# A change to a kernel

A Trainium2 kernel in Tile for eight cores. Each change is traced through the code before it is run; then its result is given, and at the end why.

## The inputs

From the reference program:

~~~python
D_MODEL = 1024
BATCH = 1
SEQ = 1024
DEPTH = 1
HEAD_DIM = 64
RET_HEADS = 8
DSA_HEADS = 8
RET_WIDTH = RET_HEADS * HEAD_DIM
DSA_WIDTH = DSA_HEADS * HEAD_DIM
MIX_WIDTH = RET_WIDTH + DSA_WIDTH
IDX_HEADS = 8
IDX_DIM = 64
TOPK_MAX = 256
RET_CHUNK = 128
Q_BLOCK = 128
D_FF = 2816
CONV_WIDTH = 3
ROPE_THETA = 10000.0
EPS = 1e-6
IN_SIZES = (RET_WIDTH, RET_WIDTH, RET_WIDTH, RET_WIDTH,
            DSA_WIDTH, HEAD_DIM, HEAD_DIM,
            IDX_HEADS * IDX_DIM, IDX_DIM, IDX_HEADS)
IN_WIDTH = 4 * RET_WIDTH + DSA_WIDTH + 2 * HEAD_DIM + IDX_HEADS * IDX_DIM + IDX_DIM + IDX_HEADS
kernel_name = "hymba_retention_dsa_convglu_sandwich"
_drawn_inputs = setup_float32
def setup_float32(seed: int = 0) -> dict:
    key = jax.random.key(0)
    ks = jax.random.split(key, 11)
    f32 = jnp.float32
    nrm = lambda k, shape, scale: jax.random.normal(k, shape, f32) * scale
    gain = lambda k: 1.0 + 0.02 * jax.random.normal(k, (DEPTH, D_MODEL), f32)
    return {
        "x": jax.random.normal(ks[0], (BATCH, SEQ, D_MODEL), f32),
        "mix_norm_pre": gain(ks[1]),
        "mix_norm_post": gain(ks[2]),
        "w_in": nrm(ks[3], (DEPTH, D_MODEL, IN_WIDTH), D_MODEL ** -0.5),
        "w_out": nrm(ks[4], (DEPTH, MIX_WIDTH, D_MODEL), MIX_WIDTH ** -0.5),
        "ffn_norm_pre": gain(ks[5]),
        "ffn_norm_post": gain(ks[6]),
        "w_up": nrm(ks[7], (DEPTH, D_MODEL, 2 * D_FF), D_MODEL ** -0.5),
        "conv_w": nrm(ks[8], (DEPTH, CONV_WIDTH, 2 * D_FF), CONV_WIDTH ** -0.5),
        "conv_b": nrm(ks[9], (DEPTH, 2 * D_FF), 0.01),
        "w_down": nrm(ks[10], (DEPTH, D_FF, D_MODEL), D_FF ** -0.5),
    }
def setup_float32(seed=0):
    import zlib
    import numpy as np
    out = dict(_drawn_inputs(seed))
    spreads = {}
    factors = {'mix_norm_post': 3.387, 'ffn_norm_pre': 3.242, 'ffn_norm_post': 4.76, 'conv_b': 6.842}
    for name, (base, spread) in spreads.items():
        noise = np.random.default_rng([zlib.crc32(name.encode()), seed]).standard_normal(out[name].shape)
        drawn = base * np.exp(spread * noise) if base else spread * noise
        out[name] = __import__('jax').numpy.asarray(drawn.astype(out[name].dtype))
    for name, factor in factors.items():
        out[name] = (out[name] * factor).astype(out[name].dtype)
    return out
def setup_inputs():
    return {k: jnp.asarray(v).astype(jnp.bfloat16) for k, v in setup_float32(0).items()}
~~~

## The kernel

This version passes the check below. Parts that the changes do not touch are left out, as marked.

~~~python
import contextlib
import numpy as np
import ml_dtypes
import concourse.bass as bass
from concourse import mybir
from concourse.replica_groups import PhysicalAddress, get_dma_mask_from_physical, logical_to_physical_core_id
BF = mybir.dt.bfloat16
F16 = mybir.dt.float16
F32 = mybir.dt.float32
ALU = mybir.AluOpType
ACT = mybir.ActivationFunctionType
PSUM = bass.MemoryType.PSUM
GROUP = [list(range(8))]
ROUNDS = 7
HALF = -512.0
NEG = -1e30
HIDDEN = -6e4
C_COS, C_SIN, C_POS, C_BRK, C_CAP, C_EI, C_GS, C_W = 0, 32, 64, 65, 67, 68, 84, 92
C_COC = C_W + 15 * ROUNDS
C_SIC, C_XI, C_KAP, C_UP, C_DN, C_MSK, C_END = C_COC + 32, C_COC + 64, C_COC + 72, C_COC + 80, C_COC + 84, C_COC + 88, C_COC + 95
UNITS = (((7, 0, 512, 0), (7, 512, 512, 512)), ((0, 0, 128, 0), (6, 0, 384, 128), (6, 384, 512, 512)),
         ((1, 0, 256, 0), (5, 0, 256, 256), (5, 256, 512, 512)), ((2, 0, 384, 0), (4, 0, 128, 384), (4, 128, 512, 512)),
         ((3, 0, 512, 0),))
SPANS = (((7, 0, 1024),), ((0, 0, 128), (6, 128, 896)), ((1, 0, 256), (5, 256, 768)), ((2, 0, 384), (4, 384, 640)), ((3, 0, 512),))
SLOT = {7: 0, 0: 1, 6: 2, 1: 3, 5: 4, 2: 5, 4: 6, 3: 7}
def input_shard_spec():
    return {"x": (None, ("core_a", "core_b", "hbm"), None)}
# ... lines 28 to 64 left out
def root_of(arm):
    first = arm.logical - arm.logical % 8
    phys = logical_to_physical_core_id(first, arm.node_id_4)
    return PhysicalAddress.from_phys(phys, node_id=arm.node_id_4)
def eight(src, dst):
    mask, n = get_dma_mask_from_physical(src, dst), 0
    for b in range(16):
        if mask >> b & 1:
            n += 1
            if n > 8:
                mask &= ~(1 << b)
    return mask
def kernel(tc, ins, outs):
    nc = tc.nc
    out = outs[0]
    PE, V, A, G, S = nc.tensor, nc.vector, nc.scalar, nc.gpsimd, nc.sync
# ... lines 81 to 83 left out
    def after(inst, earlier, cls=mybir.DependencyClass.Sync):
        tc.add_manual_dep(inst.ins, earlier.ins.name,
                          mybir.DependencyInfo(cls, mybir.DependencyReason.DATA), reason="bulk loads in turn")
    bulk_q = []
    def bulk(o, i, behind=None):
        d = S.dma_start(out=o, in_=i)
        if len(bulk_q) >= 3:
            after(d, bulk_q[-3])
        if behind is not None:
            after(d, behind)
        bulk_q.append(d)
        return d
    ORD = {mybir.EngineType.PE, mybir.EngineType.Activation, mybir.EngineType.DVE, mybir.EngineType.SP, mybir.EngineType.Pool}
    with contextlib.ExitStack() as es:
        cst = es.enter_context(tc.tile_pool(name="cst", bufs=1))
        wk = es.enter_context(tc.tile_pool(name="wk", bufs=1))
        at_cm = tc.tile_pool(name="at", bufs=1)
        at = at_cm.__enter__()
        ps_cm = tc.tile_pool(name="ps", bufs=1, space=PSUM)
# ... lines 103 to 105 left out
        def big():
            return ps.tile([128, 1024], F32, name="big", tag="big", bufs=2)
        def sm(dt=F32):
            return ps.tile([128, 512] if dt == F32 else [128, 1024], dt, name="sm", tag="sm", bufs=4)
        A.preload_act_table_set("natural_log_exp_and_others")
        xc = at.tile([128, 1024], BF, name="xc")
        S.dma_start(out=xc[:], in_=ins["x"][0])
        w_in = ins["w_in"][0].rearrange("(k p) c -> p k c", p=128)
        wi = wk.tile([128, 8, 3272], BF, name="wi", tag="wbig")
        bulk(wi[:, :, 3200:3272], w_in[:, :, 3200:3272])
        xb = wk.tile([128, 1024], BF, name="xb")
# ... lines 117 to 124 left out
        gb = cst.tile([128, 3, 1024], BF, name="gb")
        g8 = cst.tile([8, 128], BF, name="g8")
        A.dma_start(out=g8[:], in_=ins["mix_norm_pre"][0].rearrange("(k p) -> k p", p=128))
        idh = cst.tile([128, 128], F16, name="idh")
        A.dma_start(out=idh[:], in_=idh_d[:, :])
        tab = cst.tile([128, C_END], F32, name="tab")
        S.dma_start(out=tab[:], in_=tab_d[bass.ds(pid * 128, 128), :])
        pida = A.partition_id()
        for c0 in (2688, 2944):
            bulk(wi[:, :, c0:c0 + 256], w_in[:, :, c0:c0 + 256])
        eps6 = cst.tile([128, 3], F32, name="eps6")
# ... lines 136 to 138 left out
        fz = at.tile([128, 512], BF, name="fz")
        V.memset(fz[:], 0.0)
        iqT = at.tile([128, 8, 8, 16], F16, name="iqT", tag="iqs0")
        wg = at.tile([128, 1152], F16, name="wg", tag="wg")
        ev1 = at.tile([128, 8, 128], F16, name="ev1")
        V.memset(iqT[64:128], 0.0)
        V.memset(ev1[64:128], 0.0)
        V.memset(wg[:], 0.0)
        def warm(n, lhs, rhs):
            f = sm()
            for _ in range(n):
                PE.matmul(f[:], lhs, rhs, start=True, stop=True)
        def rstd(ss, n, k, name):
            t = wk.tile([128, k], F32, name=name + "a")
            A.activation(t[:], ss, ACT.Ln, scale=1.0 / n, bias=eps6[:, 0:1])
            r = wk.tile([128, k], F32, name=name + "r")
            last = A.activation(r[:], t[:], ACT.Exp, scale=-0.5)
            return r, last
        def root(r, a, b):
            A.activation(r, a, ACT.Ln, bias=b)
            return A.activation(r, r, ACT.Exp, scale=-0.5)
        def t4(src, k0):
            p = sm(F16)
            for k in range(4):
                PE.transpose(p[:, k * 128:(k + 1) * 128], src[:, (k0 + k) * 128:(k0 + k + 1) * 128], idh[:])
            return p[:, 0:512].rearrange("p (k r) -> p k r", k=4)
        warm(7, fz[:, 0:128], fz[:])
        junk = at.tile([128, 1024], BF, name="junk", tag="pr", bufs=2)
        ss0 = at.tile([128, 2], F32, name="ss0")
        r0 = wk.tile([128, 2], F32, name="r0")
        gT = at.tile([128, 8], F32, name="gT")
# ... lines 170 to 174 left out
        xs = at.tile([128, 1024], F16, name="xs", tag="t2b", bufs=2)
        hTc = at.tile([128, 8, 128], F16, name="hTc")
        for c in range(2):
            V.tensor_scalar(xs[:, c * 512:(c + 1) * 512], xc[:, c * 512:(c + 1) * 512], r0[:, 0:1], None, ALU.mult)
        def turn_c(c):
            V.tensor_tensor(hTc[:, 4 * c:4 * c + 4, :], pc_[c], gT[:, 4 * c:4 * c + 4].unsqueeze(2).to_broadcast([128, 4, 128]), ALU.mult)
# ... lines 181 to 184 left out
        iot = at.tile([128, 1024], F32, name="iot", tag="t4", bufs=3)
        G.iota(iot[:], [[1, 1024]], base=0, channel_multiplier=0, allow_small_or_imprecise_dtypes=True)
        iotp = at.tile([128, 128], F32, name="iotp")
        G.iota(iotp[:], [[1, 128]], base=0, channel_multiplier=-1, allow_small_or_imprecise_dtypes=True)
        maskb = at.tile([128, 1024], BF, name="maskb", tag="mb")
        c01 = cst.tile([128, 128], F16, name="c01")
        xs2 = at.tile([128, 1024], F16, name="xs2", tag="t2b", bufs=2)
        hTs = at.tile([128, 8, 128], F16, name="hTs")
# ... lines 193 to 195 left out
        warm(2, fz[:, 0:128], fz[:])
        def proj(dst, c0, n, h=None):
            h = hTs if h is None else h
            for k in range(8):
                PE.matmul(dst, h[:, k, :], wi[:, k, c0:c0 + n], start=(k == 0), stop=(k == 7))
        tabs = (tab[:, C_COS:C_COS + 32], tab[:, C_SIN:C_SIN + 32])
        tabc = (tab[:, C_COC:C_COC + 32], tab[:, C_SIC:C_SIC + 32])
        def rope_mul(E, src, H, name, tag, bufs, cs, between=lambda: None):
            t1 = at.tile([128, H, 2, 32], F32, name=name + "t1", tag=tag, bufs=bufs)
            t2 = at.tile([128, H, 2, 32], F32, name=name + "t2", tag=tag, bufs=bufs)
            for t, tb in ((t1, cs[0]), (t2, cs[1])):
                tb = tb.unsqueeze(1).unsqueeze(1) if len(tb.shape) == 2 else tb.unsqueeze(2)
                E.tensor_tensor(t[:], src, tb.to_broadcast([128, H, 2, 32]), ALU.mult)
                if t is t1:
                    between()
            return t1[:], t2[:]
        def rope_add(E, dst, t12, between=lambda: None):
            t1, t2 = t12
            E.tensor_tensor(dst[:, :, 0:32], t1[:, :, 0], t2[:, :, 1], ALU.subtract)
            between()
            E.tensor_tensor(dst[:, :, 32:64], t1[:, :, 1], t2[:, :, 0], ALU.add)
        def halves(p):
            return p.rearrange("p (h t d) -> p h t d", t=2, d=32)
        def heads(p):
            return p[:, 0:512].rearrange("p (h d) -> p h d", h=8)
# ... lines 221 to 225 left out
        ks2 = at.tile([128, 2, 64], F16, name="ks2")
        V.tensor_tensor(hTs[:, 4:8, :], ph[1], gT[:, 4:8].unsqueeze(2).to_broadcast([128, 4, 128]), ALU.mult)
        rope_add(V, ks2[:, 0:1], rope_mul(V, halves(pk[:, 0:64]), 1, "kr", "t2k", 3, tabc))
        pay = at.tile([128, 192], F16, name="pay")
        pay1 = at.tile([64, 128], F16, name="pay1")
        pq = [sm()]
        proj(pq[0][:, 0:256], 2688, 256)
        pkt = sm(F16)
        PE.transpose(pkt[0:64, 0:128], ks2[:, 0], idh[:])
        payw = A.copy(pay1[:], pkt[0:64, 0:128])
        ev = at.tile([128, 8, 192], F16, name="ev")
        with tc.collective(replica_groups=GROUP, shared_outs=[ev1[0:64]], sems=1) as cc:
            (recv,) = cc.sems
            inc = cc.remote_dma_broadcast_einops(ev1[0:64], pay1[:], remote_sem=recv, repeat="R p f -> S p R f")
            cc.wait_inc(recv, inc, acquire=[ev1[0:64]])
        rtab = []
        for w, col in ((0, C_XI), (1, C_KAP)):
            cs = []
            for a in range(2):
                t = at.tile([128, 8, 32], F32, name=f"rtab{w}{a}")
                G.tensor_tensor(t[:], tabc[a].unsqueeze(1).to_broadcast([128, 8, 32]),
                                tab[:, col:col + 8].unsqueeze(2).to_broadcast([128, 8, 32]), ALU.mult)
                cs.append(t[:])
            rtab.append(cs)
        rep = at.tile([128, 8, 8, 16], BF, name="rep")
        G.tensor_copy(rep[:], idh[:].rearrange("p (g i) -> p g i", g=8).unsqueeze(2).to_broadcast([128, 8, 8, 16]))
        bulk(wi[:, :, 2560:2688], w_in[:, :, 2560:2688], behind=payw)
        for i, c0 in enumerate((512, 768, 2048, 2304, 1024, 1280, 0, 256, 1536, 1792)):
            bulk(wi[:, :, c0:c0 + 256], w_in[:, :, c0:c0 + 256])
        wo = cst.tile([128, 8, 1024], BF, name="wo")
        w_out = ins["w_out"][0].rearrange("(k p) c -> p k c", p=128)
        for k in range(0, 8, 2):
            bulk(wo[:, k:k + 2], w_out[:, k:k + 2])
        for i, nm in ((1, "mix_norm_post"), (2, "ffn_norm_pre"), (3, "ffn_norm_post")):
            S.dma_start(out=gb[:, i - 1], in_=ins[nm][0:1, :].to_broadcast([128, 1024]))
        idb = cst.tile([128, 128], BF, name="idb")
        S.dma_start(out=idb[:], in_=idb_d[:, :])
        cA = cst.tile([88, 128], BF, name="cA")
        S.dma_start(out=cA[0:44, :], in_=ins["conv_b"][0].rearrange("(t p) -> t p", p=128))
        S.dma_start(out=cA[44:88, :], in_=ins["conv_w"][0, 2].rearrange("(t p) -> t p", p=128))
        cB = cst.tile([88, 128], BF, name="cB")
        S.dma_start(out=cB[:], in_=ins["conv_w"][0, 0:2].rearrange("j (t p) -> (j t) p", p=128))
        w_up = ins["w_up"][0].rearrange("(k p) c -> p k c", p=128)
        w_dn = ins["w_down"][0].rearrange("(k p) c -> p k c", p=128)
        NCH = 11
        wus = [None] * NCH
        def load_up(ci, pool, behind=None):
            tgu = pool.tile([128, 2, 8, 256], BF, name=f"wu{ci}", tag=f"wu{ci}")
            for gu in range(2):
                c0 = 2816 * gu + ci * 256
                bulk(tgu[:, gu], w_up[:, :, c0:c0 + 256], behind=behind)
            wus[ci] = tgu
        NRES = 4
        for ci in range(NRES - 2):
            load_up(ci, cst)
        CC = at.tile([128, ROUNDS, 5], F32, name="CC")
        G.memset(CC[:], 1.0)
        prev = at.tile([128, 4, 128], F16, name="prev")
        G.memset(prev[:], 0.0)
        dgm = at.tile([128, 7, 128], F16, name="dgm")
        G.tensor_tensor(dgm[:], idh[:].unsqueeze(1).to_broadcast([128, 7, 128]),
                        tab[:, C_MSK:C_MSK + 7].unsqueeze(2).to_broadcast([128, 7, 128]), ALU.mult)
        aqT = at.tile([128, 8, 8, 16], F16, name="aqT")
        G.memset(aqT[0:64], 0.0)
        def pe_t2(src, j0):
            p = sm(F16)
            for j in range(2):
                PE.transpose(p[:, j * 128:(j + 1) * 128], src[:, 2 * (j0 + j):2 * (j0 + j) + 2].rearrange("p a b -> p (a b)"), idh[:])
            return p[:, 0:256].rearrange("p (j r) -> p j r", j=2)
        def pe_t4(src):
            p = sm(F16)
            for j in range(4):
                PE.transpose(p[:, j * 128:(j + 1) * 128], src[:, 2 * j:2 * j + 2].rearrange("p a b -> p (a b)"), idh[:])
            return p[:, 0:512].rearrange("p (j r) -> p j r", j=4)
        piw = sm()
        proj(piw[:, 0:8], 3264, 8)
        pq.append(sm())
        proj(pq[1][:, 0:256], 2944, 256)
        iws = at.tile([128, 8], F32, name="iws")
        wmx = at.tile([128, 1], F32, name="wmx")
        def weights_max():
            V.tensor_reduce(wmx[:], iws[:], mybir.AxisListType.X, ALU.max, apply_absolute_value=True)
        def weights_scale():
            V.tensor_scalar(wmx[:], wmx[:], 128.0, 1e-20, ALU.mult, ALU.add)
            V.tensor_copy(gs[:], tab[:, C_GS:C_GS + 8])
            V.reciprocal(wmx[:], wmx[:])
        ei = tab[:, C_EI:C_EI + 16].unsqueeze(1).to_broadcast([128, 8, 16])
        gs = at.tile([128, 8], F16, name="gs")
        lw = at.tile([128, 8, 16], F16, name="lw", tag="t2k", bufs=3)
        iqs = at.tile([128, 8, 64], F16, name="iqs", tag="iqr")
        def half_mul(c, between=lambda: None):
            return rope_mul(V, halves(pq[c][:, 0:256]), 4, f"qr{c}", "t1k", 4, tabs, between)
        def half_add(c, t12):
            rope_add(V, iqs[:, 4 * c:4 * c + 4], t12, weights_max if c == 0 else lambda: None)
        def half_turn(c):
            p = sm(F16)
            for h in range(4):
                PE.transpose(p[0:64, h * 128:(h + 1) * 128], iqs[:, 4 * c + h], idh[:])
            (A.copy if c == 0 else V.tensor_copy)(iqT[0:64].rearrange("p g h i -> p h g i")[:, 4 * c:4 * c + 4],
                                                  p[0:64, 0:512].rearrange("p (h g i) -> p h g i", h=4, g=8))
        rqs = at.tile([128, 16, 64], F16, name="rqs")
        rv = at.tile([128, 8, 64], F16, name="rv")
        rg = at.tile([128, 512], F32, name="rg", tag="t2b", bufs=2)
        eg = at.tile([128, 512], F32, name="eg")
        spay = at.tile([128, 4, 64], BF, name="spay")
        sev = at.tile([128, 8, 4, 64], BF, name="sev")
        rT = at.tile([128, 2, 4, 128], F16, name="rT")
        sc0 = at.tile([128, 8, 128], F16, name="sc0", tag="iqs0")
        rosr = at.tile([128, 8, 64], F16, name="rosr")
        of = at.tile([128, 8, 64], F32, name="of", tag="t2b", bufs=2)
        st = {}
        def project(c0, h=hTc):
            p = sm()
            proj(p[:], c0, 512, h)
            return p
        def side(w, p):
            rf = at.tile([128, 512], F32, name="rf", tag="rf", bufs=2)
            A.copy(rf[:], p[:])
            rope_add(G, rqs[:, 8 * w:8 * w + 8], rope_mul(G, halves(rf[:]), 8, f"rr{w}", "t2k", 3, rtab[w]))
        def step_ak():
            p = sm()
            proj(p[:, 0:128], 2560, 128, hTc)
            rf = at.tile([128, 64], F32, name="rfk")
            A.copy(rf[:], p[:, 0:64])
            A.copy(pay[:, 128:192], p[:, 64:128])
            rope_add(G, ks2[:, 1:2], rope_mul(G, halves(rf[:]), 1, "akr", "t2k", 3, tabc))
        def step_akT(p):
            A.copy(pay[:, 0:128], p[:, 0:128])
            with tc.collective(replica_groups=GROUP, shared_outs=[ev[:]], sems=1) as cc:
                (recv,) = cc.sems
                inc = cc.remote_dma_broadcast_einops(ev[:], pay[:], remote_sem=recv, repeat="R p f -> S p R f")
                cc.wait_inc(recv, inc, acquire=[ev[:]])
        def step_k():
            pkk = project(512)
            side(1, pkk)
        def step_v():
            A.copy(rv[:], heads(project(1024)))
        def step_q():
            side(0, project(0))
        def step_aq():
            p = project(2048, hTs)
            rf = at.tile([128, 512], F32, name="rf", tag="rf", bufs=2)
            A.copy(rf[:], p[:])
            rope_add(G, aqs, rope_mul(G, halves(rf[:]), 8, "ar", "t2k", 3, tabs))
        def step_aqT(c):
            p = sm(F16)
            for h in range(4):
                PE.transpose(p[64:128, h * 128:(h + 1) * 128], aqs[:, 4 * c + h], idh[:])
            A.copy(aqT[64:128].rearrange("p g h i -> p h g i")[:, 4 * c:4 * c + 4],
                   p[64:128, 0:512].rearrange("p (h g i) -> p h g i", h=4, g=8))
        def step_logits():
            st["lp"] = [logits(0), logits(1)]
        def step_g():
            st["pg"] = project(1536)
        def step_gcopy():
            p = st["pg"]
            A.activation(rg[:], p[:], ACT.Relu, bias=eps6[:, 2:3])
            A.activation(eg[:], rg[:], ACT.Exp, scale=-1.0, bias=eps6[:, 2:3])
            A.activation(eg[:], eg[:], ACT.Ln, bias=1.0)
            A.activation(eg[:], eg[:], ACT.Exp, scale=-1.0)
            A.activation(rg[:], rg[:], ACT.Identity, bias=eps6[:, 1:2])
            G.tensor_tensor(eg[:], eg[:], rg[:], ALU.mult)
        def step_state():
            pst = sm()
            for j in range(4):
                PE.matmul(pst[:, j * 128:(j + 1) * 128], rqs[:, 8 + 2 * j:10 + 2 * j].rearrange("p a b -> p (a b)"),
                          rv[:, 2 * j:2 * j + 2].rearrange("p a b -> p (a b)"), start=True, stop=True)
            pst3 = pst[:, 0:512].rearrange("p (j d) -> p j d", j=4)
            for half in range(2):
                q = slice(64 * half, 64 * half + 64)
                V.tensor_tensor(spay[q], pst3[q, :, q], tab[q, C_UP:C_UP + 4].unsqueeze(2).to_broadcast([64, 4, 64]), ALU.mult)
            with tc.collective(replica_groups=GROUP, shared_outs=[sev[:]], sems=1) as cc:
                (recv,) = cc.sems
                inc = cc.remote_dma_broadcast_einops(sev[:].rearrange("p r j d -> p r (j d)"), spay[:].rearrange("p j d -> p (j d)"),
                                                     remote_sem=recv, repeat="R p f -> S p R f")
                cc.wait_inc(recv, inc, acquire=[sev[:]])
        def step_kT():
            A.copy(rT[:, 1], pe_t4(rqs[:, 8:16]))
        def step_qT():
            A.copy(rT[:, 0], pe_t4(rqs[:, 0:8]))
        def step_scores(half):
            scr = sm()
            lo = 64 * half
            for j in range(4):
                PE.matmul(scr[:, j * 128:(j + 1) * 128], rT[lo:lo + 64, 1, j, :], rT[lo:lo + 64, 0, j, :], start=True, stop=True)
            hs = slice(4 * half, 4 * half + 4)
            A.copy(sc0[:, hs], scr[:].rearrange("p (h c) -> p h c", h=4))
            G.tensor_tensor(sc0[:, hs], sc0[:, hs], c01[:].unsqueeze(1).to_broadcast([128, 4, 128]), ALU.mult)
        def step_prev():
            pp = sm()
            for m in range(7):
                PE.matmul(pp[:, 0:256], dgm[:, m], sev[:, m].rearrange("p j d -> p (j d)"), start=(m == 0), stop=(m == 6))
            pp3 = pp[:, 0:256].rearrange("p (j d) -> p j d", j=4)
            for half in range(2):
                q = slice(64 * half, 64 * half + 64)
                V.tensor_tensor(prev[q, :, q], pp3[q], tab[q, C_DN:C_DN + 4].unsqueeze(2).to_broadcast([64, 4, 64]), ALU.mult)
        def step_out():
            po = sm()
            for j in range(4):
                PE.matmul(po[:, j * 128:(j + 1) * 128], rT[:, 0, j, :], prev[:, j, :], start=True, stop=False)
                for half in range(2):
                    h = 2 * j + half
                    PE.matmul(po[:, h * 64:(h + 1) * 64], sc0[:, half * 4 + j, :], rv[:, h, :], start=False, stop=(half == 1))
            A.copy(of[:], heads(po))
            o2 = at.tile([128, 8, 64], F32, name="o2", tag="t2k", bufs=3)
            A.activation(o2[:], heads(po), ACT.Square)
            st["o2"] = o2
            G.tensor_tensor(of[:], of[:], eg[:].rearrange("p (h d) -> p h d", h=8), ALU.mult)
        def step_norm():
            oss = at.tile([128, 8], F32, name="oss")
            V.tensor_reduce(oss[:], st["o2"][:], mybir.AxisListType.X, ALU.add)
            rr, _ = rstd(oss[:], 64, 8, "rr_")
            ros = at.tile([128, 8, 64], F16, name="ros", tag="iqr")
            G.tensor_tensor(ros[:], of[:], rr[:].unsqueeze(2).to_broadcast([128, 8, 64]), ALU.mult)
            with tc.collective(replica_groups=GROUP, shared_outs=[rosr[:]], sems=1) as cc:
                (recv,) = cc.sems
                inc = cc.remote_dma_broadcast_einops(rosr[:].rearrange("p h d -> p (h d)").rearrange_multi_partition("(r i) f -> r i f", r=8),
                                                     ros[:].rearrange("p h d -> p (h d)").rearrange_multi_partition("(s i) f -> s i f", s=8),
                                                     remote_sem=recv, rearrange="R S i f -> S R i f")
                st["sent"] = cc.last_trigger
                cc.wait_inc(recv, inc, acquire=[rosr[:]])
        t12 = half_mul(0)
        V.tensor_copy(iws[:], piw[:, 0:8])
        half_add(0, t12)
        weights_scale()
        half_turn(0)
        t12 = half_mul(1, lambda: V.tensor_scalar(iws[:], iws[:], wmx[:], None, ALU.mult))
        V.tensor_tensor(lw[:], ei, iws[:].unsqueeze(2).to_broadcast([128, 8, 16]), ALU.mult)
        half_add(1, t12)
        warm(1, fz[:, 0:128], fz[:])
        pw = sm()
        PE.matmul(pw[:, 0:8], lw[:].rearrange("p h i -> p (h i)"), gs[:], start=True, stop=True)
        warm(2, fz[:, 0:128], fz[:])
        half_turn(1)
        warm(2, fz[:, 0:128], fz[:])
        V.tensor_tensor(wg[:, 0:1152].rearrange("p (g s) -> p g s", s=144)[:, :, 0:16], ei,
                        pw[:, 0:8].unsqueeze(2).to_broadcast([128, 8, 16]), ALU.mult)
        def masks():
            V.tensor_scalar(maskb[:], iot[:], tab[:, C_POS:C_POS + 1], HIDDEN, ALU.is_gt, ALU.mult)
            V.tensor_scalar(c01[:], iotp[:], 0.0, None, ALU.is_ge)
        scp = [big()[:, 0:512], big()[:, 0:512]]
        half_units = [tuple(sg for sg in u if (sg[3] < 512) == (half == 0)) for u in UNITS for half in range(2)]
        half_units = [u for u in half_units if u]
        pieces = []
        for n, u in enumerate(half_units):
            for g, c0, k, off in u:
                cuts = [c0] + [512] * (c0 < 512 < c0 + k) + [c0 + k]
                pieces += [(n, g, a, b - a, off % 512 + a - c0) for a, b in zip(cuts, cuts[1:])]
        last_of = {a // 512: (n, g) for n, g, a, k, off in pieces}
        rls = {}
        def blocks(c0, n):
            return ev[:, c0 // 128:(c0 + n) // 128, 0:128]
        def blocks1(c0, n):
            return ev1[:, c0 // 128:(c0 + n) // 128, :]
        def score(u):
            sp = sm()
            for g, c0, n, off in half_units[u]:
                PE.matmul(sp[:, off % 512:off % 512 + n], iqT[:, g].rearrange("p h i -> p (h i)"), blocks1(c0, n), start=True, stop=True)
            w = sum(sg[2] for sg in half_units[u])
            ra = at.tile([128, 512], F16, name="rl", tag="rl", bufs=6)
            if u % 2 == 0:
                A.activation(ra[:, 0:w], sp[:, 0:w], ACT.Relu, scale=0.125)
            else:
                V.tensor_scalar(ra[:, 0:w], sp[:, 0:w], 0.0, 0.125, ALU.max, ALU.mult)
            rls[u] = ra
        def weigh(u):
            for n, g, c0, k, off in pieces:
                if n == u:
                    b, o = c0 // 512, c0 % 512
                    PE.matmul(scp[b][:, o:o + k], wg[:, g * 128:(g + 1) * 128], rls[u][:, off:off + k],
                              start=(g == 7), stop=(last_of[b] == (u, g)))
# ... lines 497 to 508 left out
        isc = at.tile([128, 1024], F16, name="isc")
        ssq = at.tile([128, 3], F32, name="ssq")
# ... lines 511 to 517 left out
        sq2 = at.tile([128, 2], F32, name="sq2")
        A.activation(sq2[:], tab[:, C_BRK:C_BRK + 2], ACT.Ln, scale=ssq[:, 2:3])
        A.activation(sq2[:], sq2[:], ACT.Exp, scale=0.5)
        aqs = at.tile([128, 8, 64], F16, name="aqs")
        w0 = at.tile([128, 1], F32, name="w0")
        V.tensor_tensor(w0[:], sq2[:, 0:1], sq2[:, 1:2], ALU.add)
        W = at.tile([128, 3, ROUNDS + 1, 5], F32, name="W")
# ... lines 525 to 527 left out
        junk3 = at.tile([128, 1024], BF, name="junk3", tag="wg")
        junk2 = at.tile([128, 1024], BF, name="junk2", tag="pr", bufs=2)
        o3 = at.tile([128, 3, 5], F32, name="o3")
        mn = at.tile([128, 8], F32, name="mn")
        den = at.tile([128, 8], F32, name="den")
        rden = at.tile([128, 8], F32, name="rden")
        ats = at.tile([128, 8, 64], F16, name="ats", tag="wg")
        selb = at.tile([128, 1024], BF, name="selb", tag="mb")
        def logits(u):
            lp = big()
            for g, c0, n, off in UNITS[u]:
                PE.matmul(lp[:, off:off + n], aqT[:, g].rearrange("p h i -> p (h i)"), blocks(c0, n), start=(off % 512 == 0), stop=False)
            return lp
        lms, prs, pTs = {}, {}, {}
        def masked(u, lp):
            for g, c0, n, off in UNITS[u]:
                PE.matmul(lp[:, off:off + n], rep[:, g].rearrange("p h i -> p (h i)"), selb[:, c0:c0 + n], start=False, stop=((off + n) % 512 == 0))
            lm = at.tile([128, 1024], F32, name="lm", tag="t4", bufs=3)
            for g, off, w in SPANS[u]:
                V.tensor_scalar(lm[:, off:off + w], lp[:, off:off + w], -0.125, 3e38, ALU.mult, ALU.min, accum_out=mn[:, SLOT[g]:SLOT[g] + 1])
            lms[u] = lm
        def expo(u):
            pr = at.tile([128, 1024], F16, name="pr", tag="pr", bufs=2)
            for g, off, w in SPANS[u]:
                A.activation(pr[:, off:off + w], lms[u][:, off:off + w], ACT.Exp, bias=mn[:, SLOT[g]:SLOT[g] + 1], scale=-1.0, accum_out=den[:, SLOT[g]:SLOT[g] + 1])
            prs[u] = pr
        def turn(u):
            n = sum(w for _, _, w in SPANS[u])
            pt = sm(F16)
            for b in range(0, n, 128):
                PE.transpose(pt[:, b:b + 128], prs[u][:, b:b + 128], idh[:])
            pT = at.tile([128, 1024], F16, name="pT", tag="pT", bufs=2)
            V.tensor_copy(pT[:, 0:n], pt[:, 0:n])
            pTs[u] = pT
        def values(u):
            if u == 0:
                st["pav"] = sm()
            for g, off, w in SPANS[u]:
                for b in range(w // 128):
                    PE.matmul(st["pav"][:, SLOT[g] * 64:(SLOT[g] + 1) * 64], pTs[u][:, off + b * 128:off + (b + 1) * 128], ev[:, b, 128:192],
                              start=(b == 0), stop=(b == w // 128 - 1))
        def scale_out(u):
            a = SLOT[SPANS[u][0][0]]
            b = a + len(SPANS[u])
            V.reciprocal(rden[:, a:b], den[:, a:b])
            V.tensor_tensor(ats[:, a:b], st["pav"][:, a * 64:b * 64].rearrange("p (n d) -> p n d", d=64),
                            rden[:, a:b].unsqueeze(2).to_broadcast([128, b - a, 64]), ALU.mult)
        def att_t(u):
            p = sm(F16)
            gs_ = [g for g, _, _ in SPANS[u]]
            for n, g in enumerate(gs_):
                for par in range(2):
                    PE.transpose(p[64 * par:64 * par + 64, n * 128:(n + 1) * 128], ats[:, SLOT[g]], idh[:])
            a4 = attT[:].rearrange("p j (g i) -> p j g i", i=16)
            step = gs_[-1] - gs_[0] if len(gs_) > 1 else 1
            for par in range(2):
                q = slice(64 * par, 64 * par + 64)
                A.copy(a4[q, :, gs_[0]:gs_[-1] + 1:step],
                       p[q, 0:128 * len(gs_)].rearrange("p (g j t i) -> p t j g i", t=2, i=16, j=4)[:, par])
        step_k()
        gaps = [(step_aq,), (step_v,), (step_state, step_kT), (step_q,), (lambda: step_aqT(0),), (lambda: step_aqT(1), step_g, lambda: warm(1, idh[:], hTc[:, 0:4])),
                (step_logits, step_gcopy, step_qT)]
        def count(r, s):
            V.tensor_scalar((junk3 if s else junk)[:], isc[:], W[:, s, r, 4:5], -768.0, ALU.is_ge, ALU.add, accum_out=CC[:, r, s:s + 1])
        def weights():
            V.tensor_scalar(W[:, :, 0:ROUNDS, 0:4], tab[:, C_W:C_W + 15 * ROUNDS].rearrange("p (s r c) -> p s r c", s=3, c=5)[:, :, :, 0:4],
                            w0[:], None, ALU.mult)
        for r in range(ROUNDS):
            quad = r + 1 < ROUNDS
            count(r, 0)
            if quad:
                A.activation(junk2[:], isc[:], ACT.Sign, bias=W[:, 1, r, 4:5], accum_out=CC[:, r, 1:2])
                count(r, 2)
            if r == 0:
                weights()
            for step in gaps[r]:
                step()
            for s in ((1, 0, 2) if r + 2 < ROUNDS else (0,)):
                V.scalar_tensor_tensor(o3[:, s], CC[:, r], HALF, W[:, s, r], ALU.is_ge, ALU.mult, accum_out=W[:, s, r + 1, 4:5])
        thr = at.tile([128, 1], F32, name="thr")
        V.tensor_scalar(thr[:], W[:, 0, ROUNDS, 4:5], tab[:, C_CAP:C_CAP + 1], None, ALU.min)
        V.tensor_scalar(selb[:], isc[:], thr[:], NEG, ALU.is_lt, ALU.mult)
        retT = wk.tile([128, 4, 128], F16, name="retT")
        attT = wk.tile([128, 4, 128], F16, name="attT")
        def step_retT():
            A.copy(retT[:], pe_t4(rosr))
        def outp(ks):
            for k in ks:
                lh = retT[:, k, :] if k < 4 else attT[:, k - 4, :]
                for c in range(2):
                    PE.matmul(pm[c], lh, wo[:, k, c * 512:(c + 1) * 512], start=(k == 0), stop=(k == 7))
        masked(0, st["lp"][0])
        masked(1, st["lp"][1])
        expo(0)
        step_scores(0)
        step_scores(1)
        expo(1)
        steps = {0: (step_prev,), 1: (), 2: (step_norm,), 3: (lambda: warm(3, idh[:], hTc[:, 0:4]),), 4: (lambda: warm(3, idh[:], hTc[:, 0:4]),)}
        for u in range(5):
            if u + 2 < 5:
                masked(u + 2, logits(u + 2))
            turn(u)
            if u == 1:
                step_out()
            if u + 2 < 5:
                expo(u + 2)
            for step in steps[u]:
                step()
            if u:
                values(u - 1)
                scale_out(u - 1)
            if u >= 2:
                att_t(u - 2)
        pm = [big(), big()]
        pm = [p[:, 0:512] for p in pm]
        values(4)
        scale_out(4)
        step_retT()
        att_t(3)
        outp((0, 1))
        att_t(4)
        outp((2, 3))
        for c in range(2):
            for k in range(4, 8):
                PE.matmul(pm[c], attT[:, k - 4, :], wo[:, k, c * 512:(c + 1) * 512], start=False, stop=(k == 7))
        at_cm.__exit__(None, None, None)
        ff = es.enter_context(tc.tile_pool(name="ff", bufs=1, reuse_waits="tile"))
        wd = wk.tile([128, 22, 1024], BF, name="wd", tag="wbig")
        def load_dn(j0):
            bulk(wd[:, j0:j0 + 2], w_dn[:, j0:j0 + 2])
        load_up(NRES - 2, cst, behind=st["sent"])
        for j0 in range(0, 6, 2):
            load_dn(j0)
        load_up(NRES - 1, ff)
        HALVES = (slice(0, 512), slice(512, 1024))
        junkf = ff.tile([128, 1024], BF, name="junkf")
        def row_sum(name, srcs):
            ss = ff.tile([128, 4], F32, name=name)
            for c in range(2):
                A.activation(junkf[:, HALVES[c]], srcs[c], ACT.Square, scale=1.0 / 32, accum_out=ss[:, c:c + 1])
            V.tensor_scalar(ss[:, 2:3], ss[:, 0:1], 1e-6, None, ALU.add)
            root(ss[:, 3:4], ss[:, 1:2], ss[:, 2:3])
            return ss[:, 3:4]
        r1 = row_sum("ss1", pm)
        warm(3, idb[:], wo[:, 0, 0:512])
        warm(4, idb[:], junkf[:, HALVES[0]])
        warm(4, idb[:], junkf[:, HALVES[1]])
        t1 = ff.tile([128, 1024], F32, name="t1", tag="f4", bufs=2)
        V.tensor_tensor(t1[:, HALVES[0]], pm[0], gb[:, 0, HALVES[0]], ALU.mult)
        V.tensor_tensor(t1[:, HALVES[1]], pm[1], gb[:, 0, HALVES[1]], ALU.mult)
        h1 = ff.tile([128, 1024], F32, name="h1")
        hg = ff.tile([128, 1024], F32, name="hg", tag="f4", bufs=2)
        for c in range(2):
            V.scalar_tensor_tensor(h1[:, HALVES[c]], t1[:, HALVES[c]], r1, xb[:, HALVES[c]], ALU.mult, ALU.add)
        r2 = row_sum("ss2", [h1[:, q] for q in HALVES])
        warm(3, idb[:], junkf[:, HALVES[0]])
        warm(2, idb[:], junkf[:, HALVES[1]])
        V.tensor_tensor(hg[:, HALVES[0]], h1[:, HALVES[0]], gb[:, 1, HALVES[0]], ALU.mult)
        V.tensor_tensor(hg[:, HALVES[1]], h1[:, HALVES[1]], gb[:, 1, HALVES[1]], ALU.mult)
        pc = sm(BF)
        PE.transpose(pc[:, 0:88], cA[:], idb[0:88, 0:88])
        PE.transpose(pc[:, 128:216], cB[:], idb[0:88, 0:88])
        cv = cst.tile([128, 4, 44], F32, name="cv")
        A.copy(cv[:, 0:2], pc[:, 0:88].rearrange("p (a t) -> p a t", a=2))
        A.copy(cv[:, 2:4], pc[:, 128:216].rearrange("p (a t) -> p a t", a=2))
        hs = ff.tile([128, 1024], F16, name="hs")
        h2T = ff.tile([128, 8, 8, 18], F16, name="h2T")
        hp = ff.tile([128, 144], F16, name="hp")
        V.memset(hp[:], 0.0)
        for c in range(2):
            V.tensor_scalar(hs[:, HALVES[c]], hg[:, HALVES[c]], r2, None, ALU.mult)
        for c in range(2):
            p = t4(hs, 4 * c)
            p = p.rearrange("p k (g i) -> p k g i", g=8)
            A.copy(hp[:, bass.ds((pida + 1) // 8 * 16, 128)].rearrange("p (g k r) -> p k g r", g=8, k=8)[:, 4 * c:4 * c + 4], p[:, :, :, 14:16])
            V.tensor_copy(h2T[:, 4 * c:4 * c + 4, :, 2:18], p)
        A.preload_act_table_set("silu_and_others")
        hev = ff.tile([128, 8, 128], F16, name="hev")
        with tc.collective(replica_groups=GROUP, shared_outs=[hev[:]], sems=1) as cc:
            (recv,) = cc.sems
            inc = cc.remote_dma_broadcast_einops(hev[:], hp[:, 0:128], remote_sem=recv, repeat="R p f -> S p R f")
            hpw = cc.last_trigger
            cc.wait_inc(recv, inc, acquire=[hev[:]])
        for ci in range(NRES, NCH):
            load_up(ci, ff, behind=hpw if ci == NRES else None)
            if ci >= NRES + 2:
                load_dn(2 * ci - 6)
        load_dn(16)
        load_dn(18)
        load_dn(20)
        ps_cm.__exit__(None, None, None)
        pf_pool = es.enter_context(tc.tile_pool(name="pf", bufs=1, space=PSUM, reuse_waits="tile"))
        pf = [pf_pool.tile([128, 512], F32, name=f"pf{c}") for c in range(2)]
        pu0 = [pf_pool.tile([128, 512], F32, name="pu", tag="pu", bufs=6) for _ in range(2)]
        def first_up(j, cols):
            for gu in range(2):
                for k in range(8):
                    PE.matmul(pu0[j][:, gu * 144:gu * 144 + 144].rearrange("p (g i) -> p g i", g=8)[:, :, cols],
                              wus[0][:, gu, k, j * 128:j * 128 + 128], h2T[:, k, :, cols], start=(k == 0), stop=(k == 7))
        first_up(0, slice(2, 18))
        first_up(1, slice(2, 18))
        V.tensor_copy(h2T[:, :, :, 0:2], hev[:, bass.ds((pidv + 7) % 8, 1)].rearrange("p o (g k r) -> p (o k) g r", g=8, k=8))
        first_up(0, slice(0, 2))
        first_up(1, slice(0, 2))
        order_cm.__exit__(None, None, None)
        pend = []
        LAG = 6
        def down(j, hh, c):
            PE.matmul(pf[c][:], hh[:], wd[:, j, HALVES[c]], start=(j == 0), stop=(j == 21))
        for j in range(22):
            w = wus[j // 2]
            jj = j % 2
            if j < 2:
                pus = [pu0[j]]
            else:
                pus = [pf_pool.tile([128, 512], F32, name="pu", tag="pu", bufs=6) for _ in range(1 if j < 21 else 2)]
            pus = [pus[0], pus[-1]]
            res = []
            for gu in range(2):
                dst = pus[gu][:, gu * 144:gu * 144 + 144]
                if j < 2:
                    continue
                for k in range(8):
                    PE.matmul(dst, w[:, gu, k, jj * 128:(jj + 1) * 128], h2T[:, k].rearrange("p g i -> p (g i)"), start=(k == 0), stop=(k == 7))
            for gu in range(2):
                dst = pus[gu][:, gu * 144:gu * 144 + 144]
                t = j + 22 * gu
                d3 = dst.rearrange("p (g i) -> p g i", g=8)
                y = ff.tile([128, 128], F32, name=f"y{gu}", tag=f"y{gu}", bufs=6)
                y3 = y[:].rearrange("p (g i) -> p g i", g=8)
                A.activation(y3, d3[:, :, 2:18], ACT.Identity, scale=cv[:, 1, t:t + 1], bias=cv[:, 0, t:t + 1])
                V.scalar_tensor_tensor(y3, d3[:, :, 1:17], cv[:, 3, t:t + 1], y3, ALU.mult, ALU.add)
                V.scalar_tensor_tensor(y3, d3[:, :, 0:16], cv[:, 2, t:t + 1], y3, ALU.mult, ALU.add)
                res.append(y)
            sg = ff.tile([128, 128], F32, name="sg", tag="sg", bufs=4)
            silu = A.activation(sg[:], res[0][:], ACT.Silu)
            hh = ff.tile([128, 128], BF, name="hh", tag="hh", bufs=9)
# ... lines 765 to 773 left out
        for c in range(2):
            down(*pend[-1], c)
        with tc.issue_after(silu.ins):
            A.preload_act_table_set("natural_log_exp_and_others")
        r3 = row_sum("ss3", [p[:] for p in pf])
        t3 = ff.tile([128, 1024], F32, name="t3", tag="f4", bufs=2)
        V.tensor_tensor(t3[:, HALVES[0]], pf[0][:], gb[:, 2, HALVES[0]], ALU.mult)
        PIECES = ((0, 0, 2), (0, 2, 2), (0, 4, 4), (1, 0, 8), (2, 0, 8), (3, 0, 8))
        N4 = 256
        obs, oevs = [], []
        for i, (b, g0, ng) in enumerate(PIECES):
            oev = ff.tile([128, ng, N4], BF, name=f"oev{i}", tag=f"wu{NRES + i}")
            G.memset(oev[:], 0.0)
            oevs.append(oev)
        for b in range(4):
            ob = ff.tile([128, N4], BF, name=f"ob{b}")
            if b == 2:
                V.tensor_tensor(t3[:, HALVES[1]], pf[1][:], gb[:, 2, HALVES[1]], ALU.mult)
            V.scalar_tensor_tensor(ob[:], t3[:, b * N4:(b + 1) * N4], r3, h1[:, b * N4:(b + 1) * N4], ALU.mult, ALU.add)
            obs.append(ob)
        with tc.collective(replica_groups=GROUP, shared_outs=[o[:] for o in oevs], sems=len(PIECES)) as cc:
            for arm in tc.SwitchCoreId([mybir.EngineType.Pool]):
                rank = arm.logical % 8
                if rank > 0:
                    pa = root_of(arm)
                    for i, (b, g0, ng) in enumerate(PIECES):
                        cc.remote_dma_fused([bass.RemoteDMATransfer(
                            dma_engine_mask=eight(arm.pa.phys, pa.phys),
                            pieces=[([bass.Src(obs[b][16 * (g0 + g):16 * (g0 + g) + 16])],
                                     [bass.Dst(oevs[i][16 * rank:16 * rank + 16, g], rid=pa.rid, pnc=pa.pnc, write_sem=cc.sems[i].sem)])
                                    for g in range(ng)])])
                else:
                    cc.wait_entry_barrier(synchronizes=[o[:] for o in oevs])
                    for i in range(len(PIECES)):
                        cc.wait_inc(cc.sems[i], 56, acquire=[oevs[i][:]])
        def own(b):
            A.dma_start(out=out[0].rearrange("(g p) f -> p g f", p=128)[0:16, :, b * N4:(b + 1) * N4].rearrange("i g f -> g i f"), in_=obs[b][:])
        def others(E, i):
            b, g0, ng = PIECES[i]
            E.dma_start(out=out[0].rearrange("(g p) f -> p g f", p=128)[16:128, g0:g0 + ng, b * N4:(b + 1) * N4], in_=oevs[i][16:128])
        own(0)
        own(1)
# ... lines 816 to 824 left out
~~~

## The check

Each version is built for the chip and then run in the instruction-level simulator with its race detector on. The run must end, and the outputs must be finite and agree with the reference within bounds. A version can fail by a data race, a semaphore race, a deadlock, NaN or inf, wrong values, a read of memory that it has not written, or a refusal by the build. The simulator fills memory that was never written with NaN and refuses most reads of bytes that still belong to an earlier tile. Tile gives a tile its slot at its first write; tiles of one tag take their slots in the order in which the code first writes them, while other ready work may be reordered; a deadlock over slots is found when the kernel is built. The race detector takes semaphore waits and drains, with what follows from them, as order. Queue order serves between TensorE's matmuls and transposes, except in the row-tile case below; on another engine it does not order a compute instruction's write after an earlier compute instruction's read, whatever the distance. It also counts as data races, when nothing orders them, two engines on one PSUM bank and 32-partition quadrant, reads included; two matmuls from different row tiles of one tiling mode into one bank and quadrant; and two Pool instructions in which different Q7 cores both read or both write the same 16 partitions, the cores being counted from each operand's start partition. A wait on an engine's compute instruction covers its earlier compute instructions. Most reads of SBUF or PSUM bytes last written under another tensor's name are refused, padding included.

## Change 1, to the kernel above

~~~diff
--- before.py
+++ after.py
@@ -269,15 +269,16 @@
         w_dn = ins["w_down"][0].rearrange("(k p) c -> p k c", p=128)
         NCH = 11
         wus = [None] * NCH
-        def load_up(ci, pool, behind=None):
-            tgu = pool.tile([128, 2, 8, 256], BF, name=f"wu{ci}", tag=f"wu{ci}")
-            for gu in range(2):
+        def load_up(ci, pool, behind=None, part=(0, 1)):
+            if wus[ci] is None:
+                wus[ci] = pool.tile([128, 2, 8, 256], BF, name=f"wu{ci}", tag=f"wu{ci}")
+            for gu in part:
                 c0 = 2816 * gu + ci * 256
-                bulk(tgu[:, gu], w_up[:, :, c0:c0 + 256], behind=behind)
-            wus[ci] = tgu
+                bulk(wus[ci][:, gu], w_up[:, :, c0:c0 + 256], behind=behind)
         NRES = 4
         for ci in range(NRES - 2):
             load_up(ci, cst)
+        load_up(NRES - 2, cst, part=(0,))
         CC = at.tile([128, ROUNDS, 5], F32, name="CC")
         G.memset(CC[:], 1.0)
         prev = at.tile([128, 4, 128], F16, name="prev")
@@ -383,8 +384,7 @@
             A.activation(eg[:], rg[:], ACT.Exp, scale=-1.0, bias=eps6[:, 2:3])
             A.activation(eg[:], eg[:], ACT.Ln, bias=1.0)
             A.activation(eg[:], eg[:], ACT.Exp, scale=-1.0)
-            A.activation(rg[:], rg[:], ACT.Identity, bias=eps6[:, 1:2])
-            G.tensor_tensor(eg[:], eg[:], rg[:], ALU.mult)
+            G.tensor_scalar(rg[:], rg[:], -69.0, None, ALU.add)
         def step_state():
             pst = sm()
             for j in range(4):
@@ -419,30 +419,33 @@
             for half in range(2):
                 q = slice(64 * half, 64 * half + 64)
                 V.tensor_tensor(prev[q, :, q], pp3[q], tab[q, C_DN:C_DN + 4].unsqueeze(2).to_broadcast([64, 4, 64]), ALU.mult)
-        def step_out():
-            po = sm()
+        def step_out_mm():
+            po = st["po"] = sm()
             for j in range(4):
                 PE.matmul(po[:, j * 128:(j + 1) * 128], rT[:, 0, j, :], prev[:, j, :], start=True, stop=False)
                 for half in range(2):
                     h = 2 * j + half
                     PE.matmul(po[:, h * 64:(h + 1) * 64], sc0[:, half * 4 + j, :], rv[:, h, :], start=False, stop=(half == 1))
+        def step_out():
+            po = st["po"]
             A.copy(of[:], heads(po))
             o2 = at.tile([128, 8, 64], F32, name="o2", tag="t2k", bufs=3)
             A.activation(o2[:], heads(po), ACT.Square)
             st["o2"] = o2
             G.tensor_tensor(of[:], of[:], eg[:].rearrange("p (h d) -> p h d", h=8), ALU.mult)
+        def step_sum():
+            st["oss"] = at.tile([128, 8], F32, name="oss")
+            V.tensor_reduce(st["oss"][:], st["o2"][:], mybir.AxisListType.X, ALU.add)
         def step_norm():
-            oss = at.tile([128, 8], F32, name="oss")
-            V.tensor_reduce(oss[:], st["o2"][:], mybir.AxisListType.X, ALU.add)
+            oss = st["oss"]
             rr, _ = rstd(oss[:], 64, 8, "rr_")
             ros = at.tile([128, 8, 64], F16, name="ros", tag="iqr")
-            G.tensor_tensor(ros[:], of[:], rr[:].unsqueeze(2).to_broadcast([128, 8, 64]), ALU.mult)
+            st["sent"] = G.tensor_tensor(ros[:], of[:], rr[:].unsqueeze(2).to_broadcast([128, 8, 64]), ALU.mult)
             with tc.collective(replica_groups=GROUP, shared_outs=[rosr[:]], sems=1) as cc:
                 (recv,) = cc.sems
                 inc = cc.remote_dma_broadcast_einops(rosr[:].rearrange("p h d -> p (h d)").rearrange_multi_partition("(r i) f -> r i f", r=8),
                                                      ros[:].rearrange("p h d -> p (h d)").rearrange_multi_partition("(s i) f -> s i f", s=8),
                                                      remote_sem=recv, rearrange="R S i f -> S R i f")
-                st["sent"] = cc.last_trigger
                 cc.wait_inc(recv, inc, acquire=[rosr[:]])
         t12 = half_mul(0)
         V.tensor_copy(iws[:], piw[:, 0:8])
@@ -618,24 +621,31 @@
                     PE.matmul(pm[c], lh, wo[:, k, c * 512:(c + 1) * 512], start=(k == 0), stop=(k == 7))
         masked(0, st["lp"][0])
         masked(1, st["lp"][1])
-        expo(0)
         step_scores(0)
         step_scores(1)
+        G.tensor_tensor(eg[:], eg[:], rg[:], ALU.mult)
+        step_prev()
+        expo(0)
         expo(1)
-        steps = {0: (step_prev,), 1: (), 2: (step_norm,), 3: (lambda: warm(3, idh[:], hTc[:, 0:4]),), 4: (lambda: warm(3, idh[:], hTc[:, 0:4]),)}
         for u in range(5):
             if u + 2 < 5:
+                if u == 1:
+                    step_out_mm()
+                if u == 2:
+                    step_sum()
                 masked(u + 2, logits(u + 2))
             turn(u)
             if u == 1:
                 step_out()
+            if u == 2:
+                step_norm()
             if u + 2 < 5:
                 expo(u + 2)
-            for step in steps[u]:
-                step()
             if u:
                 values(u - 1)
                 scale_out(u - 1)
+            if u in (2, 3):
+                warm(1, idh[:], hTc[:, 0:4])
             if u >= 2:
                 att_t(u - 2)
         pm = [big(), big()]
@@ -655,7 +665,7 @@
         wd = wk.tile([128, 22, 1024], BF, name="wd", tag="wbig")
         def load_dn(j0):
             bulk(wd[:, j0:j0 + 2], w_dn[:, j0:j0 + 2])
-        load_up(NRES - 2, cst, behind=st["sent"])
+        load_up(NRES - 2, cst, behind=st["sent"], part=(1,))
         for j0 in range(0, 6, 2):
             load_dn(j0)
         load_up(NRES - 1, ff)
@@ -699,14 +709,13 @@
         for c in range(2):
             p = t4(hs, 4 * c)
             p = p.rearrange("p k (g i) -> p k g i", g=8)
-            A.copy(hp[:, bass.ds((pida + 1) // 8 * 16, 128)].rearrange("p (g k r) -> p k g r", g=8, k=8)[:, 4 * c:4 * c + 4], p[:, :, :, 14:16])
+            hpw = A.copy(hp[:, bass.ds((pida + 1) // 8 * 16, 128)].rearrange("p (g k r) -> p k g r", g=8, k=8)[:, 4 * c:4 * c + 4], p[:, :, :, 14:16])
             V.tensor_copy(h2T[:, 4 * c:4 * c + 4, :, 2:18], p)
         A.preload_act_table_set("silu_and_others")
         hev = ff.tile([128, 8, 128], F16, name="hev")
         with tc.collective(replica_groups=GROUP, shared_outs=[hev[:]], sems=1) as cc:
             (recv,) = cc.sems
             inc = cc.remote_dma_broadcast_einops(hev[:], hp[:, 0:128], remote_sem=recv, repeat="R p f -> S p R f")
-            hpw = cc.last_trigger
             cc.wait_inc(recv, inc, acquire=[hev[:]])
         for ci in range(NRES, NCH):
             load_up(ci, ff, behind=hpw if ci == NRES else None)
@@ -782,14 +791,16 @@
         N4 = 256
         obs, oevs = [], []
         for i, (b, g0, ng) in enumerate(PIECES):
-            oev = ff.tile([128, ng, N4], BF, name=f"oev{i}", tag=f"wu{NRES + i}")
-            G.memset(oev[:], 0.0)
+            k = (3, 4, 5, 0, 1, 2)[i]
+            oev = (cst if k < 3 else ff).tile([128, ng, N4], BF, name=f"oev{i}", tag=f"wu{k}")
+            V.memset(oev[:], 0.0)
             oevs.append(oev)
         for b in range(4):
             ob = ff.tile([128, N4], BF, name=f"ob{b}")
             if b == 2:
-                V.tensor_tensor(t3[:, HALVES[1]], pf[1][:], gb[:, 2, HALVES[1]], ALU.mult)
-            V.scalar_tensor_tensor(ob[:], t3[:, b * N4:(b + 1) * N4], r3, h1[:, b * N4:(b + 1) * N4], ALU.mult, ALU.add)
+                with tc.issue_after(obi.ins):
+                    V.tensor_tensor(t3[:, HALVES[1]], pf[1][:], gb[:, 2, HALVES[1]], ALU.mult)
+            obi = V.scalar_tensor_tensor(ob[:], t3[:, b * N4:(b + 1) * N4], r3, h1[:, b * N4:(b + 1) * N4], ALU.mult, ALU.add)
             obs.append(ob)
         with tc.collective(replica_groups=GROUP, shared_outs=[o[:] for o in oevs], sems=len(PIECES)) as cc:
             for arm in tc.SwitchCoreId([mybir.EngineType.Pool]):
~~~

### Trace

1. The hunks in order.
 - `load_up` gains `part` and keeps the tile in `wus[ci]`. Half 0 of `wu2` (cst) is loaded early.
 - `step_gcopy`: the ScalarE Identity with `eps6[:, 1:2]` becomes `G.tensor_scalar(rg, -69.0, add)`. The `eg*rg` product moves out.
 - `step_out` splits into `step_out_mm` (PSUM `sm`) and `step_out`. `step_norm` gives its reduce to `step_sum`. `st["sent"]` becomes a Pool instruction.
 - Main section: scores, the product and `step_prev` come before `expo(0)`. The loop is rearranged, with fewer warms.
 - The second `wu2` half is loaded with `part=(1,)`.
 - `hpw` is now the ScalarE copy into `hp`.
 - `oev` tags go from wu4..wu9 to wu3, wu4, wu5, wu0, wu1, wu2, with memsets on VectorE. `issue_after(obi.ins)` is added.

2. Is all of `wu2` written before it is read? `load_up(2, cst, part=(0,))` finds `wus[2] is None`, makes the tile and writes `[:, 0]`. The later call, `part=(1,)`, finds the tile and writes `[:, 1]` from column 2816+512. The other calls (ci 0, 1, 3, 4..10) use the default `(0, 1)`. The matmuls at j=4, 5 read gu 0 and 1, and both are loaded. The cst pool held tag wu2 before, so no byte is added.

3. Do the new `behind` handles work, and can they loop? `st["sent"]` is the result of `G.tensor_tensor`, and `after` uses `earlier.ins.name`; `payw = A.copy(...)` is already used that way. `hpw` ends as the c=1 copy. The SP load of wu4 waits for that copy, which needs `hs`, `r2` and `pm`. These come from `wo` and `gb`, loaded earlier on SP, and from `xb`, filled earlier. Nothing in that chain needs wu4, wu5 or later `wd` pieces. Closed.

4. Gate values: the old chain is Relu(p+b), Exp(-rg+b), Ln(+1), Exp(-), then rg plus `eps6[:, 1:2]`. With b=69 that gives sigmoid(p) and p. The `eps6` memsets are among the left-out lines, so -69 is not printed there. The structure needs the last bias to be -b, and exp(69) ≈ 9e29 fits in fp32, so 69 is credible. The operands are fp32 in SBUF, which Pool may touch, and the add is one-input with an immediate.

5. Is `rg` read too early or reused? Pool writes `rg` in place after ScalarE's Relu and its Exp reader, tracked by Tile as tile accesses. The product `eg*rg` follows in Pool order and waits for the ScalarE Exp. `rg` has tag t2b with two slots. Among the printed lines the order is xs, xs2, rg, of, so `of` takes the slot xs2 left. Even if `of` needed `rg`'s slot, the product is traced before `step_out`. `step_out` multiplies `of` by `eg` afterwards, so the gate is complete.

6. Do the moved blocks still have their sources? `step_prev` reads `dgm` and `sev` (acquired in `step_state`, gap r=2) and writes `prev`, whose other quarters were zeroed by `G.memset`. It is traced before `step_out_mm`. `step_out_mm` at u=1 reads `rT[:, 0]` (gap r=6), `prev`, `sc0` (both halves masked by Pool) and `rv`. All precede it. PE waiting for `sev` cannot close a cross-core loop, because every core sends in `step_state` before reaching this point.

7. Slots of `sm` (4): scr0, scr1, pp and pt0 fill them.
 - At u=1 po needs scr0 back. The freeing `A.copy(sc0...)` now precedes both `expo`s on ScalarE.
 - pt1 takes scr1's slot, and pav takes pp's after VectorE's `prev` writes, which come before masked(2) on VectorE.
 - At u=2 pt2 takes pt0's after VectorE's pT copy. The warm tile takes po's, freed by `step_out` on ScalarE. att_t's tile takes pt1's.
 - At u=3 and u=4 pav holds one slot and the remaining three rotate through pt, warm and att_t, each with an earlier reader.

8. Engine order loops: could VectorE and ScalarE wait on each other?
 - VectorE: masked0, masked1, prev, masked2, pT0, masked3, pT1, scale_out0, step_sum, masked4.
 - ScalarE: sc0 copies, expo0, expo1, expo2, of copy and Square, expo3, rstd, expo4.
 - masked3 needs a t4 slot, lm0's at the tightest, freed by expo0. expo2 needs pr0's slot, freed by turn(0) on PE, traced before it. The Square needs `step_out_mm`, on PE before logits(3). step_sum needs the Square, and rstd needs step_sum.
 - logits(3) needs lp1 freed by masked1; logits(4) needs lp2 freed by masked2.
 Every arrow points back in trace order, so no cycle forms.

9. PSUM accumulation in po: for each j, `start=True` on 128 columns, then two `start=False` onto its 64-column parts. The Trainium skill (PSUM page) says `first_mm` clears bits for the whole bank and quadrants, not data. Group j is finished before group j+1 starts, and the split keeps these 12 matmuls together. The ScalarE readers come after all of them. The two score halves are different row tiles but sit in separate `sm` banks.

10. `o2`, `oss`: `o2` (t2k) now lives until step_sum at u=2, traced before any later t2k tile in the printed lines. `st["oss"]` is set in step_sum at u=2 before `step_norm` reads it.

11. `oev` tiles: k=(3,4,5,0,1,2). Pieces with ng 2, 2, 4 go to ff wu3..wu5, and those with ng 8 to cst wu0..wu2. The largest is 8·256·2 = 4096 bytes against 8192. Both pools hold those tags (NRES=4, so wu3 is in ff) and are still open. Each `V.memset` writes the whole tile under its own name after PE's last read of the old weights: wu0 at `first_up`, wu5 at j=11. All are read long before the tail.

12. Can a peer's write to the root's `oev` race with the memset, now on VectorE? The collective declares `shared_outs=[o[:] for o in oevs]`, and the root runs `cc.wait_entry_barrier(synchronizes=[o[:] for o in oevs])`. The memset is a tracked earlier access of those tiles, so the opening of the collective that names them in `shared_outs` must take a wait on VectorE where it formerly took Pool. The peers' sends stand behind the entry of the same collective. The count is 7 peers × 8 engines = 56, unchanged. `others` reads `oevs[i][16:128]`, which ranks 1..7 fill.

13. `issue_after(obi.ins)` at b=2: `obi` was set at b=0 and again at b=1, so the name exists. The edge joins two VectorE instructions; the multiply writes t3's second half while earlier obs read the first. b=2 and b=3 read the second half after it. No loop.

14. Weighing: no fault was found. The riskiest new access is the VectorE memset of memory that peers write, closed by `shared_outs=[o[:] for o in oevs]`. What remains open is the unseen eps6 constant behind -69 and the builder's handling of the barrier across engines. The forecast is that the version passes.

Verdict before the run: it passes the check (chance of passing: 82 in 100).

### Result

The version passed the check.

## Why change 1 passed

A near version read memory that it had not written, or went out of bounds:

~~~text
concourse.bass_interp.WorkerFailure: Worker process crashed during simulation: 3 (exit code 1), 4 (exit code 1), 6 (exit code 1), 7 (exit code 1), 8 (exit code 1)
Worker 3 raised RuntimeError: Attempt to read data for sbuf tensor oev1_1750 (id: 240) accessed memory that's potentially conflicting with
- wu5_991 (line 274, id: 143)
(The other workers' errors are in this exception's `raised`, and on stderr.)
~~~

From that version to this one:

~~~diff
--- before.py
+++ after.py
@@ -792,5 +792,7 @@
         obs, oevs = [], []
         for i, (b, g0, ng) in enumerate(PIECES):
-            oev = ff.tile([128, ng, N4], BF, name=f"oev{i}", tag=f"wu{NRES + i}")
+            k = (3, 4, 5, 0, 1, 2)[i]
+            oev = (cst if k < 3 else ff).tile([128, ng, N4], BF, name=f"oev{i}", tag=f"wu{k}")
+            V.memset(oev[:], 0.0)
             oevs.append(oev)
         for b in range(4):
~~~

The near version broke at the output staging. On the root, peers write `oevs[i][16 * rank:16 * rank + 16, g]` for ranks 1 to 7, because each `Dst` names the root's `pa.rid` and `pa.pnc`. No peer fills these tiles on the other seven cores, and the slots held gate/up weights before. `V.memset(oev[:], 0.0)` is therefore the only printed write of an `oev` under its own name off the root, and it covers the whole tile.

The near version lacks exactly that line and keeps `tag=f"wu{NRES + i}"`. There i=1 gives tag `wu5`, and the message names `oev1` conflicting with `wu5`. The reader is likely the DMA in `others`, which takes `oevs[i][16:128]`; the message does not name it, and the lines that call it are left out.

The deciding rule comes from the check's statement and the message: most reads of SBUF or PSUM bytes last written under another tensor's name are refused. Changing the tags alone would only change which old weights lie there (not run). The kernel before the change was protected by `G.memset(oev[:], 0.0)`. Moving the memset to VectorE keeps that protection, and the collective's `shared_outs=[o[:] for o in oevs]` declares its order against the arriving writes.

On a chip. No chip run of this version is shown, and a pass in the simulator leaves that open.

The trace in hindsight. One detail is false: step 7 gives the rotating `sm` tiles "each with an earlier reader", but the tile in `warm` is only written by `PE.matmul` and nothing reads it. Its slot is free once that matmul is done, so the conclusion of step 7 stands. Step 11 decided it: "Each `V.memset` writes the whole tile under its own name", with 8·256·2 = 4096 bytes in an 8192-byte slot. Step 12's "which ranks 1..7 fill" holds on the root only; the other cores depend on the memset, a point the trace did not make, and step 14 ranked the barrier order above it. Step 4's 69 rests on the left-out `eps6` lines, and step 12's wait on VectorE was a guess about the builder. The pass settles both doubts for the simulator.

To carry over. When a receive tile reuses an old tile's slot and only one core's copy is filled by peers, check that on every other core a local write covers each byte that core reads, before the read.
